# A change to a kernel

A Trainium2 kernel in Tile for eight cores. Each change is traced through the code before it is run; then its result is given, and at the end why.

## The inputs

From the reference program:

~~~python
D_MODEL = 1024
BATCH = 1
SEQ = 1024
DEPTH = 1
N_META = 16
CONV_WIDTH = 3
D_CONV = D_MODEL
CONV_GROUPS = 16
SB_HEAD_DIM = 64
SB_HEADS = 16
D_ATTN = SB_HEADS * SB_HEAD_DIM
N_BRANCH = 2
D_IN = 3 * D_CONV + 3 * D_ATTN + N_BRANCH * D_MODEL
D_FF = 2816
Q_BLOCK = 128
RMS_EPS = 1e-6
kernel_name = "hybrid_shortconv_stickbreaking_convffn_block"
_drawn_inputs = setup_float32
def setup_float32(seed: int = 0) -> dict:
    key = jax.random.key(0)
    ks = jax.random.split(key, 16)
    f32 = jnp.float32
    def normal(k, shape, scale):
        return jax.random.normal(k, shape, f32) * scale
    def gain(k):
        return 1.0 + normal(k, (DEPTH, D_MODEL), 0.05)
    return {
        "x": normal(ks[0], (BATCH, SEQ, D_MODEL), 1.0),
        "meta_tokens": normal(ks[1], (N_META, D_MODEL), 1.0),
        "g_pre_mix": gain(ks[2]),
        "w_in": normal(ks[3], (DEPTH, D_MODEL, D_IN), D_MODEL ** -0.5),
        "conv_w_mix": normal(ks[4], (DEPTH, CONV_WIDTH, D_CONV), CONV_WIDTH ** -0.5),
        "w_proj_conv": normal(ks[5], (DEPTH, D_CONV, D_MODEL), D_CONV ** -0.5),
        "w_proj_attn": normal(ks[6], (DEPTH, D_ATTN, D_MODEL), D_ATTN ** -0.5),
        "b_gate": normal(ks[7], (DEPTH, N_BRANCH, D_MODEL), 0.02),
        "w_out": normal(ks[8], (DEPTH, D_MODEL, D_MODEL), D_MODEL ** -0.5),
        "g_post_mix": gain(ks[9]),
        "g_pre_ffn": gain(ks[10]),
        "w_up_gate": normal(ks[11], (DEPTH, D_MODEL, 2 * D_FF), D_MODEL ** -0.5),
        "conv_w_ffn": normal(ks[12], (DEPTH, CONV_WIDTH, D_FF), CONV_WIDTH ** -0.5),
        "w_down": normal(ks[13], (DEPTH, D_FF, D_MODEL), D_FF ** -0.5),
        "g_post_ffn": gain(ks[14]),
    }
def setup_float32(seed=0):
    import zlib
    import numpy as np
    out = dict(_drawn_inputs(seed))
    spreads = {}
    factors = {'b_gate': 8.0}
    for name, (base, spread) in spreads.items():
        noise = np.random.default_rng([zlib.crc32(name.encode()), seed]).standard_normal(out[name].shape)
        drawn = base * np.exp(spread * noise) if base else spread * noise
        out[name] = __import__('jax').numpy.asarray(drawn.astype(out[name].dtype))
    for name, factor in factors.items():
        out[name] = (out[name] * factor).astype(out[name].dtype)
    return out
def setup_inputs():
    return {k: jnp.asarray(v).astype(jnp.bfloat16) for k, v in setup_float32(0).items()}
~~~

## The kernel

This version passes the check below.

~~~python
from concourse import mybir
import concourse.bass as bass
from concourse.replica_groups import get_cc_xor_peer_info
bf = mybir.dt.bfloat16
f16 = mybir.dt.float16
f32 = mybir.dt.float32
AF = mybir.ActivationFunctionType
ALU = mybir.AluOpType
ET = mybir.EngineType
GROUPS = [list(range(8))]
EPS = 1e-6
ALL8 = ("core_a", "core_b", "hbm")
def input_shard_spec():
    return {
        "x": (None, ALL8, None),
        "conv_w_mix": (None, None, ALL8),
        "conv_w_ffn": (None, None, ALL8),
    }
class Filler:
    def __init__(self, *gens):
        self.gens = list(gens)
    def add(self, g):
        self.gens.append(g)
    def run(self, cols):
        while cols > 0 and self.gens:
            n = next(self.gens[0], None)
            if n is None:
                self.gens.pop(0)
            else:
                cols -= n
    def drain(self):
        self.run(1 << 60)
class Part:
    def __init__(self, T, half, off, rows, gout):
        self.half, self.off, self.rows, self.gout = half, off, rows, gout
        self.ways = 128 // rows
        self.cols = 1024 // self.ways
        nm = f"{half}_{off}"
        self.hrow = T([128, self.cols], bf, "hrow" + nm)
        self.s = T([128, 3], f32, "sf" + nm)
def kernel(tc, ins, outs):
    nc = tc.nc
    with tc.sbuf_pool(name="sb", bufs=1) as sb, tc.sbuf_pool(name="wk", bufs=2) as wk, tc.psum_pool(
        name="pp", bufs=2
    ) as pp:
        with tc.manual_schedule(engines={ET.PE, ET.DVE, ET.Activation, ET.SP}):
            body(tc, nc, ins, outs[0], sb, wk, pp)
def body(tc, nc, ins, out, sb, wk, pp):
    sy, sc, ve, po, pe = nc.sync, nc.scalar, nc.vector, nc.gpsimd, nc.tensor
    SYNC = mybir.DependencyInfo(mybir.DependencyClass.Sync, mybir.DependencyReason.DATA)
    def T(shape, dt, name, tag=None):
        return sb.tile(shape, dt, name=name, tag=tag or name)
    def after(ins_, dep):
        tc.add_manual_dep(ins_.ins, dep.ins.name, SYNC, reason="load order")
    def colsT(ap):
        return ap.rearrange("(k p) n -> p k n", p=128)
    xr = T([128, 1024], bf, "xr", "s4")
    mr = T([16, 1024], bf, "mr", "s3")
    vr = T([52, 128], bf, "vr")
    po.memset(vr[:], 0.0)
    sy.dma_start(out=xr[:], in_=ins["x"][0])
    sy.dma_start(out=mr[:], in_=ins["meta_tokens"][:, :])
    sy.dma_start(out=vr[0:8, :], in_=ins["g_pre_mix"][0].rearrange("(k p) -> k p", p=128))
    pid_s = sy.partition_id()
    pid_v = ve.partition_id()
    w_in = ins["w_in"][0]
    w6 = T([128, 6, 8, 128], bf, "w6", "w6")
    wq, wk_, wv, wb, wc, wh = (w6[:, i] for i in range(6))
    def win_cols(w, off):
        return sy.dma_start(out=w, in_=colsT(w_in[:, bass.ds(pid_s * 128 + off, 128)]))
    win_cols(wq, 3072)
    win_cols(wk_, 4096)
    for r0, s in ((8, "g_post_mix"), (16, "g_pre_ffn")):
        sy.dma_start(out=vr[r0 : r0 + 8, :], in_=ins[s][0].rearrange("(k p) -> k p", p=128))
    sy.dma_start(out=vr[40:43, :], in_=ins["conv_w_mix"][0])
    for m in range(3):
        n = min(128, 352 - 128 * m)
        sy.dma_start(out=vr[43 + 3 * m : 46 + 3 * m, :n], in_=ins["conv_w_ffn"][0][:, 128 * m : 128 * m + n])
    sy.dma_start(out=vr[24:40, :], in_=ins["b_gate"][0].rearrange("b (k p) -> (b k) p", p=128))
    idb = T([128, 128], bf, "idb")
    epsc = T([128, 1], f32, "epsc")
    po.memset(epsc[:], EPS)
    po.memset(idb[:], 0.0)
    po.affine_select(
        out=idb[:], in_=idb[:], pattern=[[-1, 128]], compare_op=ALU.not_equal, fill=1.0, base=0, channel_multiplier=1
    )
    dmy = T([128, 1], f32, "dmy")
    def preload(func):
        sc.activation(out=dmy[:], in_=epsc[:], func=func)
    preload(AF.Sqrt)
    junk = T([128, 1024], bf, "junk", "s2")
    xnT = T([128, 8, 1040], bf, "xnT", "xnT")
    xo = T([128, 8, 130], bf, "xo")
    xT = T([128, 8, 130], bf, "xT")
    hall = T([128, 9, 16], bf, "hall")
    xh = T([128, 16], bf, "xh")
    xs = T([128, 1024], bf, "xs", "s0")
    ms = T([16, 1024], bf, "ms", "s1")
    ss = T([128, 4], f32, "ss")
    vec = T([128, 52], f32, "vec")
    vec1 = T([128, 8], f32, "vec1")
    sc.activation(out=junk[:, 0:512], in_=xr[:, 0:512], func=AF.Square, accum_out=ss[:, 0:1])
    ve.scalar_tensor_tensor(
        out=junk[:, 512:1024],
        in0=xr[:, 512:1024],
        scalar=1.0,
        in1=xr[:, 512:1024],
        op0=ALU.mult,
        op1=ALU.mult,
        accum_out=ss[:, 1:2],
    )
    pv1 = pp.tile([128, 8], bf, name="pv1", tag="O")
    pe.transpose(pv1[:], vr[0:8, :], idb[0:8, 0:8])
    ve.tensor_scalar(out=ss[:, 1:2], in0=ss[:, 1:2], scalar1=1.0 / 1024, scalar2=EPS, op0=ALU.mult, op1=ALU.add)
    sc.activation(out=ss[:, 2:3], in_=ss[:, 0:1], func=AF.Sqrt, scale=1.0 / 1024, bias=ss[:, 1:2])
    ve.tensor_copy(vec1[:], pv1[:])
    ve.reciprocal(out=ss[:, 2:3], in_=ss[:, 2:3])
    for h in range(2):
        c = slice(512 * h, 512 * h + 512)
        ve.tensor_scalar(out=xs[:, c], in0=xr[:, c], scalar1=ss[:, 2:3], scalar2=None, op0=ALU.mult)
    tps = []
    for g in range(2):
        tp = pp.tile([128, 4, 128], bf, name="tp", tag="A")
        tps.append(tp)
        for k in range(4):
            c = 512 * g + 128 * k
            pe.transpose(tp[:, k, :], xs[:, c : c + 128], idb[:])
    sm = T([16, 2], f32, "sm")
    sc.activation(out=junk[:16, :], in_=mr[:, :], func=AF.Square, accum_out=sm[:, 0:1])
    sc.activation(out=sm[:, 1:2], in_=sm[:, 0:1], func=AF.Sqrt, scale=1.0 / 1024, bias=epsc[:16, :])
    preload(AF.Sigmoid)
    evac = []
    for k in range(0, 8, 2):
        evac.append(
            ve.tensor_tensor(
                out=xo[:, k : k + 2, 2:130],
                in0=tps[k // 4][:, k % 4 : k % 4 + 2, :],
                in1=vec1[:, k : k + 2].unsqueeze(2).broadcast_to([128, 2, 128]),
                op=ALU.mult,
            )
        )
    ve.reciprocal(out=sm[:, 1:2], in_=sm[:, 1:2])
    ve.tensor_scalar(out=ms[:], in0=mr[:], scalar1=sm[:, 1:2], scalar2=None, op0=ALU.mult)
    tm = pp.tile([128, 8, 16], bf, name="tm", tag="P")
    for k in range(8):
        pe.transpose(tm[:, k, :], ms[0:16, 128 * k : 128 * k + 128], idb[0:16, 0:16])
    ve.tensor_tensor(out=xnT[:, :, 0:16], in0=tm[:], in1=vec1[:].unsqueeze(2).broadcast_to([128, 8, 16]), op=ALU.mult)
    queue = []
    def load(fn):
        d = fn()
        if queue:
            if len(queue) >= 3:
                after(d, queue[-3])
        queue.append(d)
    lq = []
    def plan(fn):
        lq.append(fn)
    def pump(n):
        for _ in range(min(n, len(lq))):
            load(lq.pop(0))
    first = win_cols(wv, 5120)
    after(first, evac[3])
    queue.append(first)
    load(lambda: win_cols(wc, 1024))
    load(lambda: win_cols(wh, 2048))
    load(lambda: win_cols(wb, 0))
    wg = [T([128, 4, 2048], bf, f"wg{i}", f"big{i}") for i in range(2)]
    for i in range(2):
        for k in range(4):
            r0 = 512 * i + 128 * k
            load(lambda: sy.dma_start(out=wg[i][:, k, :], in_=w_in[r0 : r0 + 128, 6144:8192]))
    wpc = T([128, 8, 1024], bf, "wpc", "w1")
    wpa = T([128, 8, 1024], bf, "wpa", "w2")
    wo = T([128, 8, 1024], bf, "wo", "w3")
    for w, s in ((wpc, "w_proj_conv"), (wpa, "w_proj_attn"), (wo, "w_out")):
        for k in range(0, 8, 2):
            plan(lambda w=w, s=s, k=k: sy.dma_start(out=w[:, k : k + 2, :], in_=colsT(ins[s][0][128 * k : 128 * k + 256, :])))
    gout = {n: T([128, 8 * n], bf, f"gout{n}") for n in (64, 32)}
    for n, g in gout.items():
        for h in range(128 // n):
            plan(
                lambda g=g, n=n, h=h: sy.dma_start(
                    out=g[n * h : n * h + n, :],
                    in_=ins["g_post_ffn"][0:1, 8 * n * h : 8 * n * h + 8 * n].partition_broadcast(n),
                )
            )
    wdr = ins["w_down"][0].rearrange("(R q) n -> q R n", q=352)
    wd = [None] * 3
    def load_wd(m, tag):
        wd[m] = T([128, 8, 1024], bf, f"wd{m}", tag)
        n = min(128, 352 - 128 * m)
        for g in range(4):
            load(
                lambda: sy.dma_start(
                    out=wd[m][:n, 2 * g : 2 * g + 2, :], in_=wdr[128 * m : 128 * m + n, 2 * g : 2 * g + 2, :]
                )
            )
    y_all = T([128, 8, 130], bf, "y_all")
    o_all = T([128, 8, 130], bf, "o_all")
    with tc.collective(replica_groups=GROUPS, shared_outs=[xnT[:, :, 16:1040], hall[:, 1:9, :]], sems=5) as cc:
        for i in range(4):
            cc.remote_dma_broadcast_einops(
                xnT[:, 2 * i : 2 * i + 2, 16:1040],
                xo[:, 2 * i : 2 * i + 2, 2:130],
                remote_sem=cc.sems[i],
                repeat="R p k t -> S p k (R t)",
            )
        for i in range(4):
            cc.wait_inc(cc.sems[i], 16, acquire=[xnT[:, 2 * i : 2 * i + 2, 16:1040]])
        ones = T([128, 128], bf, "ones")
        po.memset(ones[:], 1.0)
        msk = T([128, 2, 128], f32, "msk")
        po.memset(msk[:], 1.0)
        po.affine_select(
            out=msk[:], in_=msk[:], pattern=[[0, 2], [1, 128]], compare_op=ALU.is_ge, fill=0.0, base=0, channel_multiplier=-1
        )
        qT = T([128, 1040], f16, "qT")
        kT = T([128, 1040], f16, "kT")
        v = T([128, 9, 128], bf, "v")
        po.memset(v[:, 8, :], 0.0)
        pairm = {n: T([128, 128], f32, f"pairm{n}") for n in (64, 32)}
        for n, t in pairm.items():
            for t0 in range(0, 128, n):
                po.memset(t[t0 : t0 + n], 0.0)
                po.affine_select(
                    out=t[t0 : t0 + n],
                    in_=t[t0 : t0 + n],
                    pattern=[[0, 128 // n], [-1, n]],
                    compare_op=ALU.not_equal,
                    fill=1.0,
                    base=0,
                    channel_multiplier=1,
                )
        tr = pp.tile([128, 8, 128], bf, name="tr", tag="A")
        for k in range(8):
            pe.transpose(tr[:, k, :], xr[:, 128 * k : 128 * k + 128], idb[:])
        ve.tensor_copy(xT[:, :, 2:130], tr[:])
        tm2 = pp.tile([128, 8, 16], bf, name="tm2", tag="P")
        for k in range(8):
            pe.transpose(tm2[:, k, :], mr[0:16, 128 * k : 128 * k + 128], idb[0:16, 0:16])
        ve.tensor_copy(hall[:, 0, :].rearrange("p (k t) -> p k t", k=8), tm2[:, :, 14:16])
        ve.tensor_copy(xh[:].rearrange("p (k t) -> p k t", k=8), xT[:, :, 128:130])
        cc.remote_dma_broadcast_einops(hall[:, 1:9, :], xh[:], remote_sem=cc.sems[4], repeat="R p m -> S p R m")
        cc.wait_inc(cc.sems[4], 16, acquire=[hall[:, 1:9, :]])
    pq = pp.tile([128, 2, 512], f32, name="pq", tag="A")
    pk = pp.tile([128, 2, 512], f32, name="pk", tag="A")
    pqk = pp.tile([128, 2, 16], f32, name="pqk", tag="P")
    for k in range(8):
        for t in (0, 1):
            for w, p in ((wk_, pk), (wq, pq)):
                c0 = 16 + 512 * t
                pe.matmul(p[:, t, :], w[:, k, :], xnT[:, k, c0 : c0 + 512], start=(k == 0), stop=(k == 7))
    for i, w in enumerate((wq, wk_)):
        for k in range(8):
            pe.matmul(pqk[:, i, :], w[:, k, :], xnT[:, k, 0:16], start=(k == 0), stop=(k == 7))
    for t in (0, 1):
        c0 = 16 + 512 * t
        sc.copy(out=kT[:, c0 : c0 + 512], in_=pk[:, t, :])
        ve.tensor_copy(qT[:, 528 - 512 * t : 1040 - 512 * t], pq[:, 1 - t, :])
        if t == 0:
            ve.tensor_copy(kT[:, 0:16], pqk[:, 1, :])
            ve.tensor_copy(qT[:, 0:16], pqk[:, 0, :])
    pv2 = pp.tile([128, 52], bf, name="pv2", tag="O")
    pe.transpose(pv2[:], vr[:, :], idb[0:52, 0:52])
    ve.tensor_copy(vec[:], pv2[:])
    cwm32 = vec[:, 40:43]
    cwf32 = vec[:, 43:52].rearrange("p (m j) -> p m j", m=3)
    c_sb = T([128, 1040], bf, "c_sb", "s0")
    chp = T([128, 1042], bf, "chp", "s1")
    y1 = T([128, 1040], bf, "y1", "s2")
    ysrc = T([128, 1040], bf, "ysrc", "s3")
    h_sb = T([128, 1040], bf, "h_sb", "s5")
    b_sb = T([128, 1040], bf, "b_sb", "s6")
    TT = [(0, 512), (512, 512), (1024, 16)]
    def v_work():
        for g in (1, 0, 2):
            pv = pp.tile([128, 4, 128], f32, name="pv", tag="P")
            for b in range(4 * g, min(4 * g + 4, 9)):
                m, c0 = (128, 16 + 128 * b) if b < 8 else (16, 0)
                for k in range(8):
                    pe.matmul(
                        pv[:m, b - 4 * g, :],
                        xnT[:, k, c0 : c0 + m],
                        wv[:, k, :],
                        start=(k == 0),
                        stop=(k == 7),
                    )
                    if k % 4 == 3:
                        yield 512
            if g < 2:
                sc.copy(out=v[:, 4 * g : 4 * g + 4, :], in_=pv[:])
            else:
                sc.copy(out=v[0:16, 8, :], in_=pv[0:16, 0, :])
    def proj(w, t0, n, p):
        for k in range(8):
            pe.matmul(p[:, :n], w[:, k, :], xnT[:, k, t0 : t0 + n], start=(k == 0), stop=(k == 7))
            yield n
    later = []
    def flush_later():
        while later:
            later.pop(0)()
    def conv_taps():
        ve.tensor_tensor(out=chp[:, 2:1042], in0=c_sb[:], in1=h_sb[:], op=ALU.mult)
        ve.tensor_scalar(out=y1[:], in0=chp[:, 2:1042], scalar1=cwm32[:, 2:3], scalar2=None, op0=ALU.mult)
    def conv_tap(j):
        ve.scalar_tensor_tensor(
            out=y1[:],
            in0=chp[:, j : j + 1040],
            scalar=cwm32[:, j : j + 1],
            in1=y1[:],
            op0=ALU.mult,
            op1=ALU.add,
        )
    def conv_done():
        ve.tensor_tensor(out=ysrc[:], in0=b_sb[:], in1=y1[:], op=ALU.mult)
    def conv_work():
        ve.memset(chp[:, 0:2], 0.0)
        for w, dst in ((wc, c_sb), (wh, h_sb), (wb, b_sb)):
            for t0, n in TT:
                p = pp.tile([128, 512], f32, name="pj", tag="P")
                yield from proj(w, t0, n, p)
                sc.copy(out=dst[:, t0 : t0 + n], in_=p[:, :n])
            if w is wh:
                later.append(conv_taps)
                later.append(lambda: conv_tap(1))
                later.append(lambda: conv_tap(0))
        later.append(conv_done)
    ve.tensor_copy(
        xT[:, :, 0:2].unsqueeze(1),
        hall[:, bass.ds(pid_v, 1), :].rearrange("p o (k t) -> p o k t", k=8),
    )
    ve.tensor_copy(xo[:, :, 0:2], xnT[:, :, bass.ds(pid_v * 128 + 14, 2)])
    HALF = [(0, 66), (66, 64)]
    gt = [T([128, 16, n], bf, f"gt{i}") for i, (_, n) in enumerate(HALF)]
    hT = [T([128, 8, n], bf, f"hT{i}") for i, (_, n) in enumerate(HALF)]
    gsum = [T([128, 16, n], f32, f"gsum{i}", "gsum") for i, (_, n) in enumerate(HALF)]
    junk2 = T([128, 512], bf, "junk2")
    PARTS = [Part(T, 0, 0, 64, gout[64]), Part(T, 1, 0, 32, gout[32]), Part(T, 1, 32, 32, gout[32])]
    rr = [[T([128, n], f32, f"r{i}{j}") for j in range(2)] for i, (_, n) in enumerate(HALF)]
    def gates(i):
        c0, n = HALF[i]
        for m0 in range(0, 16, 4):
            p = pp.tile([128, 4, n], f32, name="pg", tag="P")
            for m in range(m0, m0 + 4):
                c = slice(128 * m, 128 * m + 128)
                for k in range(8):
                    pe.matmul(
                        p[:, m - m0, :], wg[k // 4][:, k % 4, c], xo[:, k, c0 : c0 + n], start=(k == 0), stop=(k == 7)
                    )
                yield 8 * n
            ve.tensor_tensor(
                out=gsum[i][:, m0 : m0 + 4, :],
                in0=p[:],
                in1=vec[:, 24 + m0 : 28 + m0].unsqueeze(2).broadcast_to([128, 4, n]),
                op=ALU.add,
            )
            if i == 0:
                gates_tanh(i, m0, 4)
    def gates_tanh(i, m0, n):
        sc.activation(
            out=gt[i][:, m0 : m0 + n, :], in_=gsum[i][:, m0 : m0 + n, :], func=AF.Sigmoid
        )
    def two_banks(i):
        p = pp.tile([128, 2, 512], f32, name="pw", tag="A")
        n = HALF[i][1]
        return p[:, :, 0 : 4 * n].rearrange("p g (m t) -> p g m t", m=4)
    def square(w, src, c0, n, p):
        for m in range(8):
            for k in range(8):
                pe.matmul(
                    p[:, m // 4, m % 4, :],
                    w[:, k, 128 * m : 128 * m + 128],
                    src[:, k, c0 : c0 + n],
                    start=(k == 0),
                    stop=(k == 7),
                )
            yield 8 * n
    def g4(ap):
        return ap.rearrange("p (g m) t -> p g m t", g=2)
    def conv_mm(i, p):
        yield from square(wpc, y_all, *HALF[i], p)
    def conv_ev(i, p):
        for g in range(2):
            s = slice(4 * g, 4 * g + 4)
            ve.tensor_tensor(out=t1[i][:, s, :], in0=gt[i][:, s, :], in1=p[:, g], op=ALU.mult)
    def attn_mm(i, p):
        yield from square(wpa, o_all, *HALF[i], p)
    def attn_ev(i, p):
        for g in range(2):
            s = slice(4 * g, 4 * g + 4)
            s8 = slice(8 + 4 * g, 12 + 4 * g)
            ve.tensor_tensor(out=t2[i][:, s, :], in0=gt[i][:, s8, :], in1=p[:, g], op=ALU.mult)
            ve.tensor_tensor(out=mg[i][:, s, :], in0=t1[i][:, s, :], in1=t2[i][:, s, :], op=ALU.add)
    def out_mm(i, p):
        yield from square(wo, mg[i], 0, HALF[i][1], p)
    def out_ev(i, p):
        n = HALF[i][1]
        for g in range(2):
            s = slice(4 * g, 4 * g + 4)
            sc.activation(out=sq[i][:, s, :], in_=p[:, g], func=AF.Square)
            ve.tensor_tensor(
                out=mx[i][:, s, :],
                in0=p[:, g],
                in1=vec[:, 8:16][:, s].unsqueeze(2).broadcast_to([128, 4, n]),
                op=ALU.mult,
            )
    def norm_sum(i, j):
        n = HALF[i][1]
        ps = pp.tile([128, 66], f32, name="ps", tag="O")
        for k in range(8):
            pe.matmul(ps[:, :n], ones[:], sq[i][:, k, :], start=(k == 0), stop=(k == 7))
        r = rr[i][j]
        sc.activation(out=r[:], in_=ps[:, :n], func=AF.Sqrt, scale=1.0 / 1024, bias=epsc[:])
        ve.reciprocal(out=r[:], in_=r[:])
        return r[:].unsqueeze(1).broadcast_to([128, 8, n])
    def norm_res(i):
        c0, n = HALF[i]
        r = norm_sum(i, 0)
        ve.tensor_tensor(out=hT[i][:], in0=mx[i], in1=r, op=ALU.mult)
        ve.tensor_tensor(out=hT[i][:], in0=hT[i][:], in1=xT[:, :, c0 : c0 + n], op=ALU.add)
        sc.activation(out=sq[i], in_=hT[i][:], func=AF.Square)
    def norm_x2(i):
        n = HALF[i][1]
        r = norm_sum(i, 1)
        for g in range(2):
            s = slice(4 * g, 4 * g + 4)
            ve.tensor_tensor(
                out=x2[i][:, s, :],
                in0=hT[i][:, s, :],
                in1=rr[i][1][:].unsqueeze(1).broadcast_to([128, 4, n]),
                op=ALU.mult,
            )
    def rows(i):
        for p in PARTS:
            if p.half != i:
                continue
            ph = pp.tile([128, p.cols], bf, name="ph", tag="O")
            q = 8 // p.ways
            for k in range(8):
                pe.transpose(
                    ph[p.rows * (k // q) : p.rows * (k // q) + p.rows, 128 * (k % q) : 128 * (k % q) + 128],
                    hT[i][:, k, p.off + HALF[i][1] - 64 : p.off + HALF[i][1] - 64 + p.rows],
                    idb[:],
                )
            ve.tensor_copy(p.hrow[:], ph[:])
    osrc = T([128, 1040], bf, "osrc", "s4")
    ORDER = [7, 6, 5, 4, 3, 2, 8, 1, 0]
    fs, as_ = {}, {}
    def span(i):
        return (16 + 128 * i, 128, 144 + 128 * i) if i < 8 else (0, 16, 16)
    def scores(i):
        q0, m, n = span(i)
        f = T([128, 2, 1041], f32, f"f{i}", f"f{ORDER.index(i) % 2}")
        fs[i] = f
        for c0 in range(0, n, 512):
            w = min(512, n - c0)
            pz = pp.tile([128, 2, 512], f32, name="pz", tag="A")
            for h in range(2):
                r = slice(64 * h, 64 * h + 64)
                pe.matmul(pz[:m, h, :w], qT[r, q0 : q0 + m], kT[r, c0 : c0 + w], start=True, stop=True)
            sc.activation(out=f[:m, :, c0 : c0 + w], in_=pz[:m, :, :w], func=AF.Sigmoid, scale=-0.125)
    def survive(i):
        q0, m, n = span(i)
        f = fs[i]
        a = abuf(i)
        as_[i] = a
        ve.memset(f[:m, :, n : n + 1], 1.0)
        ve.tensor_tensor(out=f[:m, :, n - m : n], in0=f[:m, :, n - m : n], in1=msk[:m, :, 0:m], op=ALU.max)
        for h in range(2):
            g = f[:m, h, 0:n][:, ::-1]
            ve.tensor_tensor_scan(out=g, data0=g, data1=g, initial=1.0, op0=ALU.mult, op1=ALU.bypass)
            if i < 8:
                po.tensor_tensor(out=a[:, h, 128:], in0=f[:, h, 17 : n + 1], in1=f[:, h, 16:n], op=ALU.subtract)
        po.tensor_tensor(out=a[:m, :, 0:16], in0=f[:m, :, 1:17], in1=f[:m, :, 0:16], op=ALU.subtract)
    abufs = [T([128, 2, 1152], bf, f"abuf{j}", f"a{j}") for j in range(2)]
    for t in abufs:
        po.memset(t[:], 0.0)
    def abuf(i):
        w = 128 * (i + 2) if i < 8 else 16
        return abufs[ORDER.index(i) % 2][:].rearrange("p h s -> p (h s)")[:, 0 : 2 * w].rearrange("p (h s) -> p h s", h=2)
    def blocks(i):
        return [8] + list(range(i + 1))
    def flip(i):
        aT = wk.tile([128, 18, 128], bf, name="aT")
        sy.dma_start_transpose(
            out=aT[:, 0 : 2 * (i + 2), :], in_=as_[i].rearrange("p h s -> p (h s)")
        )
        return aT
    def mix_v(i, aT):
        acc = pp.tile([128, 128], f32, name="acc", tag="O")
        bl = blocks(i)
        for x, j in enumerate(bl):
            for h in range(2):
                pe.matmul(
                    acc[64 * h : 64 * h + 64, :],
                    v[:, j, 64 * h : 64 * h + 64],
                    aT[:, h * len(bl) + x, :],
                    start=(x == 0),
                    stop=(x == len(bl) - 1),
                )
        sc.copy(out=osrc[:, 16 + 128 * i : 144 + 128 * i], in_=acc[:])
    def flip8():
        aT = wk.tile([128, 18, 128], bf, name="aT")
        pt = pp.tile([128, 8, 128], bf, name="pt", tag="O")
        for h in range(2):
            pe.transpose(pt[:16, h, 0:16], as_[8][0:16, h, 0:16], idb[0:16, 0:16])
        sc.copy(out=aT[:16, 0:2, 0:16], in_=pt[:16, 0:2, 0:16])
        return aT
    def mix_v8(aT):
        acc = pp.tile([128, 128], f32, name="acc", tag="O")
        for h in range(2):
            pe.matmul(
                acc[64 * h : 64 * h + 64, 0:16], v[0:16, 8, 64 * h : 64 * h + 64], aT[:16, h, 0:16], start=True, stop=True
            )
        sc.copy(out=osrc[:, 0:16], in_=acc[:, 0:16])
    conv = conv_work()
    fill = Filler(v_work(), conv, gates(0))
    aTs = {}
    pace = [12000, 4500, 4000, 3500, 3000, 2500, 0, 2000, 1000]
    for j in range(len(ORDER) + 2):
        if j >= 2:
            fill.run(pace[j - 2])
        if j < len(ORDER):
            scores(ORDER[j])
        flush_later()
        if j >= 2:
            i = ORDER[j - 2]
            if i == 8:
                mix_v8(flip8())
            else:
                mix_v(i, aTs[i])
        if j < len(ORDER):
            i = ORDER[j]
            survive(i)
            if i < 8:
                aTs[i] = flip(i)
            pump(2)
    pump(len(lq))
    while conv in fill.gens:
        fill.run(1)
    flush_later()
    pool2 = [T([128, 2, 1040], bf, f"pool2_{i}", f"a{i}") for i in range(2)]
    def halves(j, r):
        return [pool2[j][:, r, 8 * c0 : 8 * (c0 + n)].rearrange("p (k t) -> p k t", k=8) for c0, n in HALF]
    mg, mx, sq, x2 = halves(0, 0), halves(0, 1), halves(1, 0), halves(1, 1)
    lates = [T([128, 2, 1040], f32, f"late{i}", f"f{i}") for i in range(2)]
    t1 = [lates[0][:, i, 0 : 8 * n].rearrange("p (m t) -> p m t", m=8) for i, (_, n) in enumerate(HALF)]
    t2 = [lates[1][:, 0, 0 : 8 * n].rearrange("p (m t) -> p m t", m=8) for i, (_, n) in enumerate(HALF)]
    xn2 = [T([128, 8, 8, n_], bf, f"xn2{i}", "xnT" if i == 0 else "xn2b") for i, (_, n_) in enumerate(HALF)]
    a_all = [T([128, 8, 3, 64], bf, f"a_all{i}") for i in range(2)]
    with tc.collective(
        replica_groups=GROUPS,
        shared_outs=[y_all[:], o_all[:], xn2[0][:], xn2[1][:], a_all[0][:], a_all[1][:]],
        sems=18,
    ) as cc:
        def exchange(dst, src, s):
            cc.remote_dma_broadcast_einops(
                dst[:, :, 2:130], src[:, 16:1040], remote_sem=cc.sems[s], rearrange="R p (S t) -> S p R t"
            )
            cc.remote_dma_broadcast_einops(
                dst[:, :, 0:2],
                src[:, 14:1038].rearrange("p (S t) -> p S t", S=8)[:, :, 0:2],
                remote_sem=cc.sems[s + 1],
                rearrange="R p S m -> S p R m",
            )
            cc.wait_inc(cc.sems[s], 16, acquire=[dst[:, :, 2:130]])
            cc.wait_inc(cc.sems[s + 1], 16, acquire=[dst[:, :, 0:2]])
        exchange(y_all, ysrc, 14)
        exchange(o_all, osrc, 16)
        fill.drain()
        preload(AF.Sqrt)
        pcA = two_banks(0)
        Filler(conv_mm(0, pcA)).drain()
        conv_ev(0, pcA)
        paA = two_banks(0)
        Filler(attn_mm(0, paA)).drain()
        attn_ev(0, paA)
        pcB = two_banks(1)
        Filler(conv_mm(1, pcB)).drain()
        poA = two_banks(0)
        Filler(out_mm(0, poA)).drain()
        out_ev(0, poA)
        gB = Filler(gates(1))
        gB.run(2100)
        norm_res(0)
        gB.run(4600)
        norm_x2(0)
        gB.drain()
        def gather_x2(i):
            for j in range(4):
                cc.remote_dma_broadcast_einops(
                    xn2[i][:, 2 * j : 2 * j + 2].rearrange("p k R t -> p k (R t)"),
                    x2[i][:, 2 * j : 2 * j + 2, :],
                    remote_sem=cc.sems[4 * i + j],
                    repeat="R p k t -> S p k (R t)",
                )
            for j in range(4):
                cc.wait_inc(cc.sems[4 * i + j], 16, acquire=[xn2[i][:, 2 * j : 2 * j + 2]])
        gather_x2(0)
        gates_tanh(1, 0, 8)
        gates_tanh(1, 8, 8)
        preload(AF.Sqrt)
        conv_ev(1, pcB)
        paB = two_banks(1)
        Filler(attn_mm(1, paB)).drain()
        attn_ev(1, paB)
        wu = T([128, 8, 704], bf, "wu", "w6")
        for s in range(2):
            load(
                lambda: sy.dma_start(
                    out=wu[:, :, 352 * s : 352 * s + 352],
                    in_=colsT(ins["w_up_gate"][0][:, bass.ds(pid_s * 352 + 2816 * s, 352)]),
                )
            )
        load_wd(0, "big0")
        load_wd(1, "big1")
        for k in range(8):
            ve.tensor_scalar(
                out=wu[:, k, :], in0=wu[:, k, :], scalar1=vec[:, 16 + k : 17 + k], scalar2=None, op0=ALU.mult
            )
        rows(0)
        poB = two_banks(1)
        Filler(out_mm(1, poB)).drain()
        out_ev(1, poB)
        load_wd(2, "w2")
        uat = T([128, 2, 3, 8, 130], bf, "uat", "w1")
        ua = uat[:, 0]
        aT = [uat[:, 1, :, :, 64 * i : 64 * i + 64] for i in range(2)]
        def up_mm(i, m, pu, pg):
            nm = min(128, 352 - 128 * m)
            off = HALF[i][1] - 64
            for k in range(8):
                lu = wu[:, k, 128 * m : 128 * m + nm]
                lg = wu[:, k, 352 + 128 * m : 352 + 128 * m + nm]
                if i == 0:
                    for h in range(2):
                        pe.matmul(
                            pu[:nm, h, 0:264], lu, xn2[0][:, k, 4 * h : 4 * h + 4, :], start=(k == 0), stop=(k == 7)
                        )
                else:
                    pe.matmul(pu[:nm, 0, :], lu, xn2[1][:, k], start=(k == 0), stop=(k == 7))
                pe.matmul(pg[:nm, :], lg, xn2[i][:, k, :, off:], start=(k == 0), stop=(k == 7))
                yield 1040
        def up_ev(i, m, pu, pg):
            nm = min(128, 352 - 128 * m)
            if i == 0:
                for h in range(2):
                    sc.copy(
                        out=ua[:nm, m, 4 * h : 4 * h + 4, 0:66],
                        in_=pu[:nm, h, 0:264].rearrange("p (R t) -> p R t", R=4),
                    )
            else:
                sc.copy(out=ua[:nm, m, :, 66:130], in_=pu[:nm, 0, :].rearrange("p (R t) -> p R t", R=8))
            c1 = wk.tile([128, 8, 64], bf, name="c1")
            o = 64 * i
            ve.tensor_scalar(
                out=c1[:nm], in0=ua[:nm, m, :, o + 2 : o + 66], scalar1=cwf32[:nm, m, 2:3], scalar2=None, op0=ALU.mult
            )
            for j in (1, 0):
                ve.scalar_tensor_tensor(
                    out=c1[:nm],
                    in0=ua[:nm, m, :, o + j : o + j + 64],
                    scalar=cwf32[:nm, m, j : j + 1],
                    in1=c1[:nm],
                    op0=ALU.mult,
                    op1=ALU.add,
                )
            def fin():
                sc.activation(out=c1[:nm], in_=c1[:nm], func=AF.Gelu_apprx_tanh)
                ve.tensor_tensor(
                    out=aT[i][:nm, m], in0=pg[:nm, :].rearrange("p (R t) -> p R t", R=8), in1=c1[:nm], op=ALU.mult
                )
                s = cc.sems[8 + 3 * i + m]
                cc.remote_dma_broadcast_einops(
                    a_all[i][:nm, :, m, :],
                    aT[i][:nm, m],
                    remote_sem=s,
                    rearrange="R p S t -> S p R t",
                )
                cc.wait_inc(s, 16, acquire=[a_all[i][:nm, :, m, :]])
            return fin
        def up_tiles():
            return (
                pp.tile([128, 2, 512], f32, name="pu", tag="A"),
                pp.tile([128, 512], f32, name="pg2", tag="P"),
            )
        pu, pg = up_tiles()
        f0 = Filler(up_mm(0, 0, pu, pg))
        f0.run(2000)
        norm_res(1)
        f0.run(4000)
        norm_x2(1)
        f0.drain()
        rows(1)
        gather_x2(1)
        gall = T([128, 2, 8, 512], bf, "gall", "w3")
        flat = gall[:].rearrange("p a R n -> p (a R n)")
        gath = []
        o = 0
        for p in PARTS:
            gath.append(flat[:, o : o + 8 * p.cols].rearrange("p (R n) -> p R n", R=8))
            o += 8 * p.cols
        for g in gath:
            po.memset(g[:, 1:8], 0.0)
        fin = up_ev(0, 0, pu, pg)
        fin()
        for i, m in ((0, 1), (0, 2), (1, 0), (1, 1), (1, 2)):
            pu, pg = up_tiles()
            Filler(up_mm(i, m, pu, pg)).drain()
            up_ev(i, m, pu, pg)()
        preload(AF.Sqrt)
    with tc.collective(replica_groups=GROUPS, shared_outs=[g[:, 1:8] for g in gath], sems=3) as cc:
        def down(p, pd):
            i = p.half
            for m in range(3):
                nm = min(128, 352 - 128 * m)
                for R in range(8):
                    for h in range(p.ways):
                        pe.matmul(
                            pd[p.rows * h : p.rows * h + p.rows, :],
                            a_all[i][:nm, R, m, p.off : p.off + p.rows],
                            wd[m][:nm, R, p.cols * h : p.cols * h + p.cols],
                            start=(m == 0 and R == 0),
                            stop=(m == 2 and R == 7),
                        )
                    yield p.cols
        def finish(j, p, pd):
            tf = lates[1][:, 1, 0 : p.cols]
            pt = pp.tile([128, 1], f32, name="pt", tag="P")
            pe.matmul(pt[:], pairm[p.rows][:], p.s[:, 0:1], start=True, stop=True)
            sc.activation(out=p.s[:, 1:2], in_=pt[:], func=AF.Sqrt, scale=1.0 / 1024, bias=epsc[:])
            ve.reciprocal(out=p.s[:, 2:3], in_=p.s[:, 1:2])
            ve.scalar_tensor_tensor(
                out=tf, in0=pd[:], scalar=p.s[:, 2:3], in1=p.gout[:], op0=ALU.mult, op1=ALU.mult
            )
            ve.tensor_tensor(out=gath[j][:, 0, :], in0=tf, in1=p.hrow[:], op=ALU.add)
            for arm in tc.SwitchCoreId([ET.Pool], n=128):
                rank = arm.logical % 8
                if rank:
                    to = get_cc_xor_peer_info(arm.logical, rank)
                    cc.remote_dma(
                        gath[j][:, rank, :],
                        gath[j][:, 0, :],
                        remote_sem=cc.sems[j],
                        pid=to.peer_pid,
                        routing_id=to.peer_routing_id,
                        dma_engine_mask=to.peer_dma_mask,
                    )
                else:
                    cc.wait_entry_barrier(synchronizes=[gath[j][:, 1:8]])
                    n = 0
                    for r in range(1, 8):
                        n += get_cc_xor_peer_info(arm.logical + r, r).peer_dma_mask.bit_count()
                    cc.wait_inc(cc.sems[j], n, acquire=[gath[j][:, 1:8]])
        prev = None
        for j, p in enumerate(PARTS):
            pd = pp.tile([128, p.cols], f32, name="pd", tag="O")
            f = Filler(down(p, pd))
            if prev:
                f.run(1800)
                finish(*prev)
            f.drain()
            sc.activation(out=junk2[:, 0 : p.cols], in_=pd[:], func=AF.Square, accum_out=p.s[:, 0:1])
            prev = (j, p, pd)
        finish(*prev)
    ov = out[0].rearrange("(R t) n -> t R n", R=8)
    for j, p in enumerate(PARTS):
        t0 = 64 * p.half + p.off
        for h in range(p.ways):
            r, c = slice(p.rows * h, p.rows * h + p.rows), slice(p.cols * h, p.cols * h + p.cols)
            (sy if h % 2 == 0 else sc).dma_start(out=ov[t0 : t0 + p.rows, :, c], in_=gath[j][r])
~~~

## The check

Each version is built for the chip and then run in the instruction-level simulator with its race detector on. The run must end, and the outputs must be finite and agree with the reference within bounds. A version can fail by a data race, a semaphore race, a deadlock, NaN or inf, wrong values, a read of memory that it has not written, or a refusal by the build. The simulator fills memory that was never written with NaN and refuses most reads of bytes that still belong to an earlier tile. Tile gives a tile its slot at its first write; tiles of one tag take their slots in the order in which the code first writes them, while other ready work may be reordered; a deadlock over slots is found when the kernel is built.

## Change 1, to the kernel above

~~~diff
--- before.py
+++ after.py
@@ -354,8 +354,7 @@
                 in1=vec[:, 24 + m0 : 28 + m0].unsqueeze(2).broadcast_to([128, 4, n]),
                 op=ALU.add,
             )
-            if i == 0:
-                gates_tanh(i, m0, 4)
+            gates_tanh(i, m0, 4)
     def gates_tanh(i, m0, n):
         sc.activation(
             out=gt[i][:, m0 : m0 + n, :], in_=gsum[i][:, m0 : m0 + n, :], func=AF.Sigmoid
@@ -469,9 +468,13 @@
         for h in range(2):
             g = f[:m, h, 0:n][:, ::-1]
             ve.tensor_tensor_scan(out=g, data0=g, data1=g, initial=1.0, op0=ALU.mult, op1=ALU.bypass)
+            po.tensor_tensor(out=a[:m, h, 0:16], in0=f[:m, h, 1:17], in1=f[:m, h, 0:16], op=ALU.subtract)
             if i < 8:
                 po.tensor_tensor(out=a[:, h, 128:], in0=f[:, h, 17 : n + 1], in1=f[:, h, 16:n], op=ALU.subtract)
-        po.tensor_tensor(out=a[:m, :, 0:16], in0=f[:m, :, 1:17], in1=f[:m, :, 0:16], op=ALU.subtract)
+                if i >= 3:
+                    flip(i, h, h + 1)
+        if i < 3:
+            flip(i, 0, 2)
     abufs = [T([128, 2, 1152], bf, f"abuf{j}", f"a{j}") for j in range(2)]
     for t in abufs:
         po.memset(t[:], 0.0)
@@ -480,12 +483,14 @@
         return abufs[ORDER.index(i) % 2][:].rearrange("p h s -> p (h s)")[:, 0 : 2 * w].rearrange("p (h s) -> p h s", h=2)
     def blocks(i):
         return [8] + list(range(i + 1))
-    def flip(i):
-        aT = wk.tile([128, 18, 128], bf, name="aT")
+    def flip(i, h0, h1):
+        if i == 8:
+            return
+        if h0 == 0:
+            aTs[i] = wk.tile([128, 18, 128], bf, name="aT")
         sy.dma_start_transpose(
-            out=aT[:, 0 : 2 * (i + 2), :], in_=as_[i].rearrange("p h s -> p (h s)")
+            out=aTs[i][:, h0 * (i + 2) : h1 * (i + 2), :], in_=as_[i][:, h0:h1].rearrange("p h s -> p (h s)")
         )
-        return aT
     def mix_v(i, aT):
         acc = pp.tile([128, 128], f32, name="acc", tag="O")
         bl = blocks(i)
@@ -514,31 +519,42 @@
             )
         sc.copy(out=osrc[:, 0:16], in_=acc[:, 0:16])
     conv = conv_work()
-    fill = Filler(v_work(), conv, gates(0))
+    fill = Filler(v_work(), conv, gates(0), gates(1))
     aTs = {}
-    pace = [12000, 4500, 4000, 3500, 3000, 2500, 0, 2000, 1000]
-    for j in range(len(ORDER) + 2):
-        if j >= 2:
-            fill.run(pace[j - 2])
-        if j < len(ORDER):
-            scores(ORDER[j])
-        flush_later()
-        if j >= 2:
-            i = ORDER[j - 2]
-            if i == 8:
-                mix_v8(flip8())
-            else:
-                mix_v(i, aTs[i])
-        if j < len(ORDER):
-            i = ORDER[j]
+    def mix(i):
+        if i == 8:
+            mix_v8(flip8())
+        else:
+            mix_v(i, aTs[i])
+    STEPS = [
+        (0, 7, None),
+        (1500, 6, None),
+        (14000, 5, None),
+        (7600, 4, 7),
+        (5500, 3, 6),
+        (4500, 2, 5),
+        (4000, 8, 4),
+        (500, 1, None),
+        (3500, 0, 3),
+        (4000, None, 2),
+        (2000, None, 8),
+        (2000, None, 1),
+        (1000, None, 0),
+    ]
+    for cols, i, done in STEPS:
+        fill.run(cols)
+        if i is not None:
+            scores(i)
+        if done is not None:
+            mix(done)
+        if i is not None:
             survive(i)
-            if i < 8:
-                aTs[i] = flip(i)
             pump(2)
+        if i == 0:
+            while conv in fill.gens:
+                fill.run(1)
+            flush_later()
     pump(len(lq))
-    while conv in fill.gens:
-        fill.run(1)
-    flush_later()
     pool2 = [T([128, 2, 1040], bf, f"pool2_{i}", f"a{i}") for i in range(2)]
     def halves(j, r):
         return [pool2[j][:, r, 8 * c0 : 8 * (c0 + n)].rearrange("p (k t) -> p k t", k=8) for c0, n in HALF]
@@ -577,15 +593,17 @@
         attn_ev(0, paA)
         pcB = two_banks(1)
         Filler(conv_mm(1, pcB)).drain()
+        conv_ev(1, pcB)
         poA = two_banks(0)
         Filler(out_mm(0, poA)).drain()
         out_ev(0, poA)
-        gB = Filler(gates(1))
-        gB.run(2100)
+        paB = two_banks(1)
+        fB = Filler(attn_mm(1, paB))
+        fB.run(1600)
         norm_res(0)
-        gB.run(4600)
+        fB.drain()
+        attn_ev(1, paB)
         norm_x2(0)
-        gB.drain()
         def gather_x2(i):
             for j in range(4):
                 cc.remote_dma_broadcast_einops(
@@ -597,13 +615,6 @@
             for j in range(4):
                 cc.wait_inc(cc.sems[4 * i + j], 16, acquire=[xn2[i][:, 2 * j : 2 * j + 2]])
         gather_x2(0)
-        gates_tanh(1, 0, 8)
-        gates_tanh(1, 8, 8)
-        preload(AF.Sqrt)
-        conv_ev(1, pcB)
-        paB = two_banks(1)
-        Filler(attn_mm(1, paB)).drain()
-        attn_ev(1, paB)
         wu = T([128, 8, 704], bf, "wu", "w6")
         for s in range(2):
             load(
~~~

### Trace

1. The diff, in its order.
   - `gates`: `gates_tanh` now runs for both halves (`gsum`, `gt`).
   - `survive`: the 16-column meta subtraction moves into the head loop; `flip` is called from here, per head for `i >= 3`, once for both heads below that (`abufs`, `f`).
   - `flip(i, h0, h1)`: allocates `aTs[i]` in `wk` (bufs=2, name `aT`) and transposes a slice.
   - Main loop: `STEPS` replaces `ORDER`/`pace`; mixes come later; `flush_later` runs only at `i == 0`; `gates(1)` joins the filler.
   - Second collective: `conv_ev(1)` and `attn_mm(1)`/`attn_ev(1)` move before `norm_x2(0)`; the late tanh and a `preload(AF.Sqrt)` go (PSUM tag A).

2. Does `gates(1)` in the filler clash over `gsum`, which shares one slot? `v_work` yields 9·2·512 = 9216, `conv` 3·8·1040 = 24960, `gates(0)` 16·528 = 8448, `gates(1)` 16·512 = 8192. The steps' running totals are 0, 1500, 15500, 23100, 28600, 33100, 37100, 37600, 41100, 45100, 47100, 49100, 50100. `gates(1)` starts at 42624, after every sigmoid of half 0 has been issued, so `gsum[1]` takes its slot after the reads of `gsum[0]`. The last 716 columns go in `fill.drain()`, before `preload(AF.Sqrt)`. `conv_ev(1)` then reads a written `gt[1]`.

3. Does `later` still run whole? `conv` ends at 34176, inside the step with total 37100. The flush at `i == 0` runs `conv_taps`, `conv_tap(1)`, `conv_tap(0)` and `conv_done` in that order, before `exchange(y_all, ysrc, 14)`. The order of `ysrc` stands.

4. PSUM tag A in the second collective, for the `two_banks` tiles: `pcA`, `paA`, `pcB`, `poA`, `paB`, `poB` over two slots. `paB` needs `pcB` released; `conv_ev(1, pcB)` is now issued before `out_mm(0)`. `poB` needs `poA` released, which `out_ev(0)` does. `t1[1]` is row 1 of `lates[0]`, apart from `t1[0]`. `t2[0]` and `t2[1]` overlap, but the second is written by `attn_ev(1)` after `attn_ev(0)` has been issued on the same engine, and Tile tracks the overlap.

5. Shapes of the split `flip`. For i = 7, `as_[7][:, 1:2]` has 1152 columns at flat offset 1152, and the output is blocks 9 to 17 of 18. `mix_v` reads `aT[:, h * len(bl) + x, :]` with `len(bl)` = 9, which agrees. For i = 2, `flip(2, 0, 2)` writes blocks 0 to 7. The Pool operands are all SBUF, so the Trainium skill's rule that GpSimd cannot touch PSUM (PSUM page) is kept.

6. Is the content of `as_[8]` still there when `mix(8)` reads it? `ORDER.index(8)` is 6 and `ORDER.index(0)` is 8, so both use `abufs[0]`. The steps are `(4000, 8, 4)`, `(500, 1, None)`, `(3500, 0, 3)`, `(4000, None, 2)`, `(2000, None, 8)`. `survive(0)` therefore writes `a[:m, 0, 0:16]`, flat columns 0 to 15 of `abufs[0]`, before `flip8` reads `as_[8][0:16, 0, 0:16]`, the same bytes. Head 0 of the meta rows then gets the weights of block 0. Tile orders the read behind that write, so this is a value fault and not a race. It reaches only `osrc[0:64, 0:16]`, hence the halo columns 14 and 15, and so output tokens 0 and 1. The size against the bound is not printed.

7. Slots of `aT`. Both `aTs[i] = wk.tile([128, 18, 128], bf, name="aT")` and the tile in `flip8` carry the name `aT` in `wk`, which has `bufs=2`; no line changes that. First writes in code order: 7 (step index 0), 6 (1), 5 (2), 4 (3), 3 (4), 2 (5), 1 (7), 0 (8), then 8 (10), whose first write is `sc.copy(out=aT[:16, 0:2, 0:16], ...)`.

8. First trips. `flip(5)` at index 2 is the third tile, so it needs the slot of 7. `mix(7)` comes at index 3. On PE the work before it is filler and `scores(4)`, which needs the slot of `f6`; its release depends on `survive(6)` alone. Nothing there depends on `flip(5)`. SP merely stalls: the `pump(2)` loads behind it are not needed by that PE work, and the `wg` loads were issued earlier.

9. Middle trip. `flip(2)` at index 5 needs the slot of 4, released by `mix(4)` at index 6. Before that on PE stands `scores(8)`, which needs `f3` released. Pool's reads of `f3` write `abufs[0]` after `flip(5)`, whose slot `mix(7)` freed at index 3. `flip(1)` at index 7 needs the slot of 3, freed by `mix(3)` at index 8; `scores(0)` before it needs `f8` released, whose Pool write waits for `flip(3)`, which needs only `mix(5)` at index 5. This trip advances.

10. Last trips. `flip(0)` at index 8 needs the slot of 2, freed by `mix(2)` at index 9. After that, 1 and 0 hold both slots. At index 10 the copy in `flip8` needs a third live tile. The next tile to be released is 1, by `mix_v(1)` at index 11.

11. Can `mix_v(1)` run ahead? `tc.manual_schedule` names PE and Activation, so each keeps its written order. On PE, `mix_v8` stands before `mix_v(1)` and reads `aT[:16, h, 0:16]`, which the ACT copy has to write. The copy waits for the slot of 1, that slot waits for `mix_v(1)`, and `mix_v(1)` waits behind `mix_v8`. The cycle is closed.

12. Could 8 take the slot of 2 in place of 0? First writes within a tag keep code order, and 0 is written at index 8, before 8 at index 10. The old loop escaped this: `mix(8)` at j = 8 came before `flip(0)`, when only tile 1 was live beside it.

13. Ranking. The slot cycle of steps 10 and 11 holds on every schedule and is found when the kernel is built, before any value is computed. The overwritten `as_[8]` of step 6 would show only in a run, and its size is unsure. The forecast is a deadlock over the `aT` slots.

Verdict before the run: it deadlocks (chance of passing: 3 in 100).

### Result

The version deadlocked.

~~~text
concourse.bass_interp.DeadlockException: Deadlock detected!
Tile gall_1693 (needed by I-1694, InstMemset from kernel.py::715) is waiting for a slot of tag 'w3' of pool 'sb' (bufs=1); all of that tag's slots are held by wo_202.
Tile aT_1051 (needed by I-1055, InstTensorCopy from kernel.py::512) is waiting for a slot of tag 'aT' (without tag= or offset=, a tile's tag is its name) of pool 'wk' (bufs=2); all of that tag's slots are held by aT_839, aT_927.
Tile wd0_1509 (needed by I-1510, InstDMACopy from kernel.py::194) is waiting for a slot of tag 'big0' of pool 'sb' (bufs=1); all of that tag's slots are held by wg0_190.
If the tiles on a line above must be live at the same time, raise bufs= for their tag or give some of them another tag.
Core 0, ins I-1057, InstMatmult from kernel.py::517 deadlocked waiting for instruction I-1055, InstTensorCopy from kernel.py::512 to complete in instruction I-1057
Core 0, ins I-1058, InstMatmult from kernel.py::517 deadlocked waiting for instruction I-1055, InstTensorCopy from kernel.py::512 to complete in instruction I-1058
Core 0, ins I-1058, InstMatmult from kernel.py::517 deadlocked waiting for instruction I-1057, InstMatmult from kernel.py::517 to start in instruction I-1058
Core 0, ins I-1059, InstTensorCopy from kernel.py::520 deadlocked waiting for instruction I-1058, InstMatmult from kernel.py::517 to complete in instruction I-1059
Core 0, ins I-1059, InstTensorCopy from kernel.py::520 deadlocked waiting for instruction I-1057, InstMatmult from kernel.py::517 to complete in instruction I-1059
Core 0, ins I-1059, InstTensorCopy from kernel.py::520 deadlocked waiting for instruction I-1055, InstTensorCopy from kernel.py::512 to start in instruction I-1059
Core 0, ins I-1061, InstActivation from kernel.py::359 deadlocked waiting for instruction I-1059, InstTensorCopy from kernel.py::520 to start in instruction I-1061
[cut]
~~~

## Trying a fix

Steps 10 and 11 found this fault: `aT_1051` waits for tag `aT`, held by `aT_839` and `aT_927`, while the matmuls at kernel.py::517 wait for copy I-1055 at 512. The overwrite of `as_[8]` in step 6 needs mending too. A repair must give tile 8 its own bytes, and this one also mixes it before `survive(0)`.

~~~diff
--- before.py
+++ after.py
@@ -506,5 +506,5 @@
         sc.copy(out=osrc[:, 16 + 128 * i : 144 + 128 * i], in_=acc[:])
     def flip8():
-        aT = wk.tile([128, 18, 128], bf, name="aT")
+        aT = T([128, 2, 16], bf, "aT8")
         pt = pp.tile([128, 8, 128], bf, name="pt", tag="O")
         for h in range(2):
@@ -535,9 +535,8 @@
         (4500, 2, 5),
         (4000, 8, 4),
-        (500, 1, None),
+        (500, 1, 8),
         (3500, 0, 3),
         (4000, None, 2),
-        (2000, None, 8),
-        (2000, None, 1),
+        (4000, None, 1),
         (1000, None, 0),
     ]
~~~

Tile 8 leaves tag `aT`, so tile 0 waits only for `mix(2)`, which PE reaches freely. `mix(8)` now precedes `survive(0)`; it waits for `survive(8)`, whose `abufs[0]` write needs `flip(3)` and hence only `mix(5)`. The filler totals stay. The new tile adds 64 bytes per partition to an SBUF total of roughly 207 KiB against 208, so space is a small risk. A hidden fault in the moved second-half work remains possible. Chance of passing: 84 in 100.

The patched version passed the check.

The run confirms that the slot cycle is gone and that the patched version, not run on a chip, stays within the bounds. The patch cures the fault. It also keeps `survive(0)` from overwriting `as_[8]` before `flip8` reads it. It gives up most of the delay of `mix(8)`, now one step after `survive(8)` and not four. The words "must give tile 8 its own bytes" in the try are too strong: the kernel before the change kept tile 8 on the tag `aT` and passed, because it mixed 8 after `mix(2)` and before `flip(0)`. With the order of the second hunk the separate tile is needed: on the tag `aT`, tile 8 at index 7 would wait for the slot of 3, which `mix(3)` frees only at index 8, behind `mix_v8` on PE. The size of the value error is not printed.

## Why change 1 failed

Without `tag=` or `offset=`, a tile's tag is its name, so tiles made by two helpers under one name in one pool draw on the same `bufs`. When all of them are held, a new tile can get its slot only if the last read of the tile that it replaces does not wait, directly or through other work, for the new tile's writer or reader. Here that read stands behind the new tile's reader on PE, which is kept in written order. Before the change, `mix(8)` ran before `flip(0)`, with one slot free. The same order kept `survive(0)` off the bytes of `as_[8]`.

On a chip. The build stops while the instructions are being ordered, so no program exists and nothing reaches a chip.

The trace in hindsight. The forecast of a deadlock was right, by the true cause. Steps 10 and 11 decided it.

Step 2 is false in "The last 716 columns go in `fill.drain()`": `run` spends whole yields and overshoots. In the failing version the issued totals are 1536, 15872, 23680, 29440, 34048, 38400, 38928, 42624, 46720, 48768 and 50816. All the matmuls of `gates(1)` are therefore issued by the `(2000, None, 1)` step, and its last sigmoids in the `(1000, None, 0)` run.

Step 6's second fault holds in the code. The build stopped before it could show, and the patched version removes it by placing `mix(8)` at index 7, before `survive(0)`.

To carry over. When a software-pipelined loop is reordered, list for each pool tag the tiles first written but not yet last read at every step, counting tiles of other helpers that share the name. Compare the count with `bufs`, and check whether the read that frees the slot stands behind the waiting work on an in-order engine. Do the same for buffers reused by index, such as `abufs`: the last read of the old content has to stand before the next write in the code.
